# A change to a kernel

A Trainium2 kernel in Tile for eight cores. Each change is traced through the code before it is run; then its result is given, and at the end why.

## The inputs

From the reference program:

~~~python
D_MODEL = 1024
BATCH = 1
SEQ = 1024
DEPTH = 1
ML_H = 4
ML_HD = D_MODEL // 8
ML_W = ML_H * ML_HD
ML_CONV = 4
ML_CHUNK = 64
ATT_H = 8
ATT_KV = 2
ATT_HD = 64
ATT_W = ATT_H * ATT_HD
WINDOW = 128
ATT_BLOCK = WINDOW
ROPE_THETA = 10000.0
MIX_W = ML_W + ATT_W
IN_COLS = 4 * ML_W + 2 * ML_H + ATT_W + 2 * ATT_KV * ATT_HD
D_FF = 2816
FFN_CONV = 3
N_MOD = 6
RMS_EPS = 1e-6
kernel_name = "hybrid_mlstm_swa_convffn_layer"
_drawn_inputs = setup_float32
def setup_float32(seed: int = 0) -> dict:
    key = jax.random.key(0)
    ks = jax.random.split(key, 24)
    f32 = jnp.float32
    nrm = lambda k, shp, s: jax.random.normal(k, shp, f32) * s
    gain = lambda k, shp: 1.0 + 0.05 * jax.random.normal(k, shp, f32)
    L = DEPTH
    f_bias = jnp.linspace(3.0, 6.0, ML_H, dtype=f32)[None, :] + nrm(ks[7], (L, ML_H), 0.1)
    return {
        "x": nrm(ks[0], (BATCH, SEQ, D_MODEL), 1.0),
        "c": nrm(ks[1], (BATCH, D_MODEL), 1.0),
        "w_ada": nrm(ks[2], (L, D_MODEL, N_MOD * D_MODEL), 0.5 * D_MODEL ** -0.5),
        "b_ada": nrm(ks[3], (L, N_MOD * D_MODEL), 0.02),
        "pre_mix_g": gain(ks[4], (L, D_MODEL)),
        "w_in": nrm(ks[5], (L, D_MODEL, IN_COLS), D_MODEL ** -0.5),
        "ml_conv_w": nrm(ks[6], (L, ML_CONV, 2 * ML_W), ML_CONV ** -0.5),
        "ml_conv_b": nrm(ks[8], (L, 2 * ML_W), 0.02),
        "ml_i_b": nrm(ks[9], (L, ML_H), 0.1),
        "ml_f_b": f_bias,
        "ml_norm_g": gain(ks[10], (L, ML_H, ML_HD)),
        "attn_sinks": nrm(ks[11], (L, ATT_H), 1.0),
        "attn_norm_g": gain(ks[12], (L, ATT_W)),
        "w_out": nrm(ks[13], (L, MIX_W, D_MODEL), MIX_W ** -0.5),
        "post_mix_g": gain(ks[14], (L, D_MODEL)),
        "pre_ffn_g": gain(ks[15], (L, D_MODEL)),
        "w_up": nrm(ks[16], (L, D_MODEL, 2 * D_FF), D_MODEL ** -0.5),
        "ffn_conv_w": nrm(ks[17], (L, FFN_CONV, 2 * D_FF), FFN_CONV ** -0.5),
        "ffn_conv_b": nrm(ks[18], (L, 2 * D_FF), 0.02),
        "w_down": nrm(ks[19], (L, D_FF, D_MODEL), D_FF ** -0.5),
        "post_ffn_g": gain(ks[20], (L, D_MODEL)),
    }
def setup_float32(seed=0):
    import zlib
    import numpy as np
    out = dict(_drawn_inputs(seed))
    spreads = {}
    factors = {'pre_mix_g': 3.941,
     'ml_conv_b': 64.0,
     'ml_i_b': 200.0,
     'ml_norm_g': 7.908,
     'attn_sinks': 22.9,
     'attn_norm_g': 4.366,
     'post_mix_g': 4.058,
     'pre_ffn_g': 2.942,
     'ffn_conv_b': 7.449,
     'post_ffn_g': 4.208}
    for name, (base, spread) in spreads.items():
        noise = np.random.default_rng([zlib.crc32(name.encode()), seed]).standard_normal(out[name].shape)
        drawn = base * np.exp(spread * noise) if base else spread * noise
        out[name] = __import__('jax').numpy.asarray(drawn.astype(out[name].dtype))
    for name, factor in factors.items():
        out[name] = (out[name] * factor).astype(out[name].dtype)
    return out
def setup_inputs():
    return {k: jnp.asarray(v).astype(jnp.bfloat16) for k, v in setup_float32(0).items()}
~~~

## The kernel

This version passes the check below. Parts that the changes do not touch are left out, as marked.

~~~python
import math
import numpy as np
import ml_dtypes
import concourse.bass as bass
from concourse import mybir
from concourse.replica_groups import get_dma_mask_from_physical, logical_to_physical_core_id
BF = mybir.dt.bfloat16
F32 = mybir.dt.float32
I32 = mybir.dt.int32
ET = mybir.EngineType
OP = mybir.AluOpType
AF = mybir.ActivationFunctionType
AX = mybir.AxisListType
NEG = -1e30
EPS = 1e-6
LN_S = math.log(0.25 / math.sqrt(128.0))
def input_shard_spec():
    return {
        "w_down": (None, "hbm", None),
        "w_ada": (None, ("core_a", "core_b", "hbm"), None),
        "c": (None, ("core_a", "core_b", "hbm")),
    }
def _consts():
# ... lines 24 to 26 left out
    bfc[:, 0:128] = eye
    bfc[:, 128:256] = np.where(s[:, None] <= s[None, :], 0.0, NEG)
    kj = np.arange(256)[None, :]
    rel = s[:, None] + 128 - kj
# ... lines 31 to 39 left out
    for b in range(8):
        kt[b, :, 0:128] = eye
        kt[b, :, 148:276] = rope[128 * b:128 * b + 128]
        kt[b, :, 276:404] = rope[128 * b + 128:128 * b + 256]
        am = np.where(ok & (kj >= 128) if b == 0 else ok, 0.0, NEG).astype(ml_dtypes.bfloat16)
        kt[b, :, 404:532] = am.view(np.float32)
        pc = kt[b, :, 128:148]
        pc[:, 0] = 1.0 if b > 0 else 0.0
        pc[:, 1] = 1.0 if b % 2 == 0 else 0.0
        for j in range(8):
            pc[:, 2 + j] = 1.0 if 6 - j < b else 0.0
            pc[:, 10 + j] = 0.0 if 6 - j < b else NEG
    return kt.reshape(1024, 532), bfc.astype(ml_dtypes.bfloat16)
def _peer(arm, r):
    ph = logical_to_physical_core_id(arm.logical - arm.logical % 8 + r, 0)
    me = int(arm) % 128
    return dict(pid=ph % 8, routing_id=arm.pa.rid, dma_engine_mask=get_dma_mask_from_physical(me, ph))
def _from(arm, r):
    ph = logical_to_physical_core_id(arm.logical - arm.logical % 8 + r, 0)
    return bin(get_dma_mask_from_physical(ph, int(arm) % 128)).count("1")
def kernel(tc, ins, outs):
# ... lines 61 to 65 left out
    V, S, G, T = nc.vector, nc.scalar, nc.gpsimd, nc.tensor
    dep = mybir.DependencyInfo(mybir.DependencyClass.Sync, mybir.DependencyReason.DATA)
    def x2d(n):
        a = ins[n]
        return a.rearrange("o a b -> (o a) b")
    with tc.sbuf_pool(name="sb", bufs=1) as sb, tc.psum_pool(name="ps", bufs=1) as ps:
        def st(shape, dt, name, tag=None):
            return sb.tile(shape, dt, name=name, tag=tag or name)
        def pt(shape=(128, 512), dt=F32, tag="b", bufs=4, name="pb"):
            return ps.tile(list(shape), dt, name=name, tag=tag, bufs=bufs)
        def rsqrt(y, x, bias, scale=1.0):
            t = sb.tile([128, 4], F32, name="lt", tag="lt", bufs=2)[:, 0:x.shape[1]]
            S.activation(t, x, AF.Ln, bias=bias, scale=scale)
            S.activation(y, t, AF.Exp, scale=-0.5)
# ... lines 80 to 86 left out
        gath = st([128, 4, 7, 256], BF, "gath")
        warm = st([128, 512], BF, "warm")
        stf = stall[:].rearrange("p a b -> p (a b)").bitcast(F32)
        V.memset(halo1[:], 0.0)
        V.memset(halo2[:], 0.0)
        G.memset(stf[:, 1000:1862], 0.0)
        V.memset(stf[:, 0:1000], 0.0)
        V.memset(warm[:], 0.0)
        rows5 = [st([128, 128], BF, n) for n in ("ah", "al", "nMh", "nMl", "E2r")]
        for t_ in rows5:
# ... lines 97 to 102 left out
        epsc = st([128, 1], F32, "epsc")
        zr = st([4, 128], F32, "zr")
        lnS = st([128, 1], F32, "lnS")
        hxo = st([128, 8, 132], BF, "hxo")
# ... lines 107 to 110 left out
        V.memset(lnS[:], LN_S)
        V.memset(zr[:], 0.0)
        V.memset(hxo[:, :, 0:2], 0.0)
        V.memset(hxo[:, :, 130:132], 0.0)
# ... lines 115 to 120 left out
        def ld(t, src, eng=None):
            return (eng or nc.sync).dma_start(out=t, in_=src)
        with tc.manual_schedule(engines={ET.PE, ET.Activation, ET.DVE, ET.Pool, ET.SP}), \
             tc.collective(replica_groups=[list(range(8))],
# ... lines 125 to 127 left out
            A_ = nc.scalar
# ... lines 129 to 131 left out
            ld(wa1[:], wada[:, 0:2048])
            S.preload_act_table_set("natural_log_exp_and_others")
            ld(cvec[:], ins["c"].rearrange("o k -> k o"), A_)
            cb = st([128, 256], BF, "cb")
# ... lines 136 to 162 left out
            am = kt[:, 404:532].bitcast(BF)
            pc = kt[:, 128:148]
            bif = st([4, 2], BF, "bif")
            chain = []
            def bulk(t, src):
                d = ld(t, src)
                if len(chain) >= 3:
                    tc.add_manual_dep(d.ins, chain[-3].ins.name, dep, reason="pace")
                chain.append(d)
            wi = {"v": wi_v}
            def load_wi(nm, lo, n):
                t = st([128, 8, n], BF, "wi_" + nm)
                wi[nm] = t
                for i in range(n // 256):
                    bulk(t[:, :, i * 256:(i + 1) * 256], win[:, :, lo + i * 256:lo + (i + 1) * 256])
            def load_main():
                bulk(wi_v[:, 4:8, 0:256], win[:, 4:8, 1024:1280])
                bulk(wi_v[:, :, 256:512], win[:, :, 1280:1536])
                for d in chain:
                    tc.add_manual_dep(d.ins, m1mm.ins.name, dep, reason="pace")
                ld(kt[:, 0:148], d_kt[bass.ds(pid * 128, 128), 0:148])
                load_wi("k", 512, 512)
                ld(kt[:, 148:532], d_kt[bass.ds(pid * 128, 128), 148:532])
                load_wi("kv", 2568, 256)
                load_wi("a", 2056, 512)
                load_wi("q", 0, 512)
            def load_main2():
                load_wi("o", 1536, 512)
                n0 = len(chain)
                for i in range(2):
                    bulk(wa2[:, i * 2048:(i + 1) * 2048], wada[:, 2048 + i * 2048:4096 + i * 2048])
                for m in smc:
                    tc.add_manual_dep(chain[n0 - 1].ins, m.ins.name, dep, reason="pace")
                for i in (2, 3, 0, 1):
                    bulk(wo[:, 2 * i:2 * i + 2, :], wov[:, 2 * i:2 * i + 2, :])
            wa2 = st([128, 4096], BF, "wa2")
            wo = st([128, 8, 1024], BF, "wo")
            wov = x2d("w_out").rearrange("(k p) n -> p k n", p=128)
            wupv = x2d("w_up").rearrange("(k p) n -> p k n", p=128)
            wu = {}
            def load_wu(j, tag):
                n = 256 if j < 5 else 128
                t = st([128, 8, 2, n], BF, f"wu{j}", tag)
                wu[j] = t
                for gv in range(2):
                    bulk(t[:, :, gv, :], wupv[:, :, bass.ds(cc_ * 1408 + gv * 2816 + j * 256, n)])
            wd = {}
            wdv = x2d("w_down").rearrange("(k p) n -> p k n", p=128)
            def load_wd(j, tag):
                n = 4 if j < 2 else 3
                t = st([128, 4, 1024], BF, f"wd{j}", tag)
                wd[j] = t
                for i in range(0, n, 2):
                    m = min(n, i + 2)
                    bulk(t[:, i:m, :], wdv[:, 4 * j + i:4 * j + m, :])
            pw = pt(tag="y")
            def fill(t, n):
                for _ in range(n):
                    T.matmul(t, warm[:, 0:128], warm[:], start=True, stop=True)
            def warmup(n):
                fill(pw[:], n)
            warmup(5)
            ce = st([128, 1], F32, "ce")
            S.activation(ce[:], cvec[:], AF.Exp, scale=-1.0)
            V.tensor_scalar_add(ce[:], ce[:], 1.0)
            V.reciprocal(ce[:], ce[:])
            cact = st([128, 1], BF, "cact")
            V.tensor_tensor(cact[:], cvec[:], ce[:], OP.mult)
            pm = pt(tag="y")
            m1mm = None
            for j in range(16):
                mm = T.matmul(pm[:, j:j + 1], wa1[:, j * 128:(j + 1) * 128], cact[:], start=True, stop=True)
                m1mm = mm
            m1p = st([128, 16], F32, "m1p")
            V.tensor_copy(m1p[:], pm[:, 0:16])
            inc = cx.remote_dma_broadcast_einops(mod1[:], m1p[:], remote_sem=s_m1, repeat="R p f -> S p R f")
            load_main()
            ld(bif[:, 0:1], ins["ml_i_b"].rearrange("o h -> h o"), G)
            ld(bif[:, 1:2], ins["ml_f_b"].rearrange("o h -> h o"), G)
            ld(crC[0:8, :], rows("post_mix_g"), G)
            ld(crC[8:16, :], rows("pre_ffn_g"), G)
            ld(crC[16:24, :], rows("post_ffn_g"), G)
            cx.wait_inc(s_m1, inc, acquire=[mod1[:]])
            ssx = st([128, 2], F32, "ssx")
            rx = st([128, 2], F32, "rx")
            junk = st([128, 1024], BF, "junk")
            xso = st([128, 1024], BF, "xso", "S2c")
            xsh = st([128, 1024], BF, "xsh", "S2d")
            S.activation(junk[:], xo[:], AF.Square, accum_out=ssx[:, 1:2])
            rsqrt(rx[:, 1:2], ssx[:, 1:2], epsc[:], 1.0 / 1024)
            S.activation(junk[:], xh[:], AF.Square, accum_out=ssx[:, 0:1])
            pca = pt(dt=BF, shape=(128, 1024), tag="y")
            T.transpose(pca[:, 0:56], crA[:], ident[0:56, 0:56])
            cA = st([128, 56], F32, "cA")
            V.tensor_copy(cA[:], pca[:, 0:56])
            warmup(2)
            V.tensor_scalar_mul(xso[:], xo[:], rx[:, 1:2])
            rsqrt(rx[:, 0:1], ssx[:, 0:1], epsc[:], 1.0 / 1024)
            dq = st([128, 32, 128], BF, "dq", "S8")
            def build_dq(tiles, eng):
                for i in tiles:
                    for tap in range(4):
                        c_ = tap * 8 + i
                        if eng is G:
                            G.tensor_tensor(dq[:, c_, :], ident, ccol[:, c_:c_ + 1].to_broadcast([128, 128]), OP.mult)
                        else:
                            V.tensor_scalar_mul(dq[:, c_, :], ident, ccol[:, c_:c_ + 1])
            AB1 = st([128, 16], F32, "AB1")
            V.tensor_reduce(AB1[:], mod1[:].rearrange("p r f -> p f r"), AX.X, OP.add)
            V.tensor_tensor(AB1[:], AB1[:], cA[:, 8:24], OP.add)
            V.scalar_tensor_tensor(AB1[:, 8:16], AB1[:, 8:16], 1.0, cA[:, 0:8], OP.add, OP.mult)
            phs = []
            def x_t(xs_):
                for k4 in range(2):
                    ph = pt(dt=BF, shape=(128, 1024))
                    for kk in range(4):
                        k = 4 * k4 + kk
                        T.transpose(ph[:, kk * 128:(kk + 1) * 128], xs_[:, k * 128:(k + 1) * 128], ident)
                    phs.append(ph)
            x_t(xso)
            pcc = pt(dt=BF, shape=(128, 1024), tag="y")
            T.transpose(pcc[:, 0:48], crow[0:48, :], ident[0:48, 0:48])
            ccol = st([128, 48], F32, "ccol")
            V.tensor_copy(ccol[:], pcc[:, 0:48])
            hT = st([128, 8, 256], BF, "hT", "S4")
            def h_evac(own):
                for kk in range(4):
                    for k4 in range(2):
                        k = 4 * k4 + kk
                        dst = hT[:, k, own * 128:own * 128 + 128]
                        src = phs[(0 if own else 2) + k4][:, kk * 128:(kk + 1) * 128]
                        if k4 == 0:
                            V.tensor_scalar(dst, src, AB1[:, 8 + k:9 + k], AB1[:, k:k + 1], OP.mult, OP.add)
                        else:
                            S.activation(dst, src, AF.Identity, bias=AB1[:, k:k + 1], scale=AB1[:, 8 + k:9 + k])
            h_evac(1)
            build_dq((4, 5, 6, 7), G)
            V.tensor_scalar_mul(xsh[:], xh[:], rx[:, 0:1])
            pg = pt(tag="y")
            pv = pt(tag="y")
            def v_mm(n0, k):
                T.matmul(pv[:, n0 * 256:n0 * 256 + 256], hT[:, k, 128:256], wi["v"][:, k, n0 * 256:n0 * 256 + 256], start=k == 0, stop=k == 7)
            for k in (0, 4, 1, 5, 2, 6, 3, 7):
                T.matmul(pg[:, 0:8], hT[:, k, 128:256], wg[:, k, :], start=k == 0, stop=k == 7)
                v_mm(0, k)
            gsb = st([128, 8], F32, "gsb")
            V.tensor_copy(gsb[:], pg[:, 0:8])
            x_t(xsh)
            for k in range(8):
                v_mm(1, k)
            h_evac(0)
            pgT = pt(shape=(128, 4, 128), tag="y")
            for gi in (1, 0):
                T.transpose(pgT[0:4, gi, :], gsb[:, gi * 4:gi * 4 + 4], identf)
            bfc_ = st([4, 2], F32, "bfc")
            V.tensor_copy(bfc_[:], bif[:])
            row = lambda n: st([4, 128], F32, n)
            fr, fn, ir, ge, Fr, ar, Mr = (row(n) for n in ("fr", "fn", "ir", "ge", "Fr", "ar", "Mr"))
            V.tensor_scalar_add(fr[:], pgT[0:4, 1, :], bfc_[:, 1:2])
            V.scalar_tensor_tensor(fn[:], fr[:], -1.0, fr[:], OP.mult, OP.max)
            S.activation(ge[:], fn[:], AF.Exp, scale=-1.0)
            S.activation(ge[:], ge[:], AF.Ln, bias=1.0)
            V.scalar_tensor_tensor(fr[:], fr[:], 0.0, ge[:], OP.min, OP.subtract)
            V.tensor_tensor_scan(Fr[:], fr[:], zr[:], 0.0, OP.add, OP.add)
            V.tensor_scalar_add(ir[:], pgT[0:4, 0, :], bfc_[:, 0:1])
            V.tensor_tensor(ar[:], ir[:], Fr[:], OP.subtract)
            V.tensor_tensor_scan(Mr[:], ar[:], ar[:], NEG, OP.max, OP.max)
            S.preload_act_table_set("exp_and_others")
            qkT = st([128, 8, 128], BF, "qkT", "S2d")
            wie = st([128, 8, 132], BF, "pre")
            def qk_proj(base, jps=(0, 1)):
                for jp in jps:
                    pu = pt(shape=(128, 2, 256))
                    for jj in range(2):
                        qk_mm(base, jp, jj, pu)
                    qk_cp(base, jp, pu)
            def qk_mm(base, jp, jj, pu):
                j = 2 * jp + jj
                for k in range(8):
                    T.matmul(pu[:, jj, 0:131], wi["q" if base == 0 else "k"][:, k, j * 128:(j + 1) * 128], hT[:, k, 125:256], start=k == 0, stop=k == 7)
            def qk_cp(base, jp, pu):
                i = base + 2 * jp
                V.tensor_scalar_mul(wie[:, i:i + 2, 0:3], pu[:, :, 0:3], pc[:, 0:1])
                (S.copy if jp == (base == 0) else V.tensor_copy)(wie[:, i:i + 2, 3:131], pu[:, :, 3:131])
            def qk_conv(base, mm_only=False):
                pq_ = pt(shape=(128, 4, 128))
                for j in range(4):
                    i = base + j
                    T.matmul(pq_[:, j, :], crow[:], ident[:, 32 + i:33 + i].to_broadcast([128, 128]), start=True, stop=False)
                    for tap in range(4):
                        T.matmul(pq_[:, j, :], dq[:, tap * 8 + i, :], wie[:, i, tap:tap + 128], start=False, stop=tap == 3)
                if mm_only:
                    return pq_
                qk_silu(base, pq_)
            thq = []
            def qk_silu(base, pq_, both=True):
                th = sb.tile([128, 4, 128], F32, name="th", tag="rp1", bufs=1)
                S.activation(th[:], pq_[:], AF.Tanh, scale=0.5)
                if both:
                    V.scalar_tensor_tensor(qkT[:, base:base + 4, :], th[:], 1.0, pq_[:], OP.add, OP.mult)
                else:
                    thq.append(th)
            def gate_cols():
                pT_ = pt(tag="y")
                id4 = identf[0:4, 0:4]
                T.matmul(pT_[:, 12:16], Mr[:, 127:128].to_broadcast([4, 128]), id4, start=True, stop=True)
                T.matmul(pT_[:, 16:20], Fr[:, 127:128].to_broadcast([4, 128]), id4, start=True, stop=True)
                T.transpose(pT_[:, 0:4], ar[:], id4)
                T.transpose(pT_[:, 4:8], Mr[:], id4)
                T.transpose(pT_[:, 8:12], Fr[:], id4)
                return pT_
            qk_proj(4)
            S.copy(vaug[:, :, 0:128], pv[:].rearrange("p (h d) -> p h d", h=4))
            pq4 = qk_conv(4, True)
            pT_ = gate_cols()
            T.transpose(pT_[:, 256:512].bitcast(BF)[:, 0:24], crC[:], ident[0:24, 0:24])
            GC = st([128, 20], F32, "GC")
            V.tensor_copy(GC[:], pT_[:, 0:20])
            cC = st([128, 24], F32, "cC")
            acol, MF, AFt = GC[:, 0:4], GC[:, 4:12], GC[:, 12:20]
            wsb = st([128, 4], F32, "wsb")
            V.tensor_tensor(wsb[:], acol, AFt[:, 0:4], OP.subtract)
            S.activation(wsb[:], wsb[:], AF.Exp, bias=lnS[:])
            stm = st([128, 532], BF, "stm")
            V.tensor_copy(stm[:, 516:532].bitcast(F32), AFt)
            wv = st([128, 4, 129], BF, "wv")
            V.tensor_copy(ah, ar[:])
            V.tensor_tensor(al, ar[:], ah, OP.subtract)
            V.tensor_tensor(wv[:], vaug[:], wsb[:].unsqueeze(2).to_broadcast([128, 4, 129]), OP.mult)
            qk_silu(4, pq4)
            V.tensor_copy(cC[:], pT_[:, 256:512].bitcast(BF)[:, 0:24])
            pkv = pt(shape=(128, 2, 256))
            def kv_proj(i):
                for k in range(8):
                    T.matmul(pkv[:, i, :], hT[:, k, i * 128:(i + 1) * 128], wi["kv"][:, k, :], start=k == 0, stop=k == 7)
            kv_proj(0)
            kv_proj(1)
            S.copy(va[:, :, :, 0:64], pkv[:, :, 128:256].rearrange("p t (h d) -> p t h d", h=2))
            ktok = st([128, 512], BF, "ktok")
            pk = pt(dt=BF, shape=(128, 1024), tag="y")
            for h in range(4):
                T.transpose(pk[:, h * 128:(h + 1) * 128], qkT[:, 4 + h, :], ident)
            S.copy(ktok[:], pk[:, 0:512])
            def q_proj():
                pq = pt()
                for k in range(8):
                    T.matmul(pq[:, 0:256], hT[:, k, 128:256], wi["a"][:, k, len(pqs) * 256:(len(pqs) + 1) * 256], start=k == 0, stop=k == 7)
                pqs.append(pq)
# ... lines 411 to 413 left out
            for i in range(2):
                pC = pt(shape=(128, 2, 256), tag="y")
                for hh in range(2):
                    h = 2 * i + hh
                    T.matmul(pC[:, hh, 0:129], ktok[:, h * 128:(h + 1) * 128], wv[:, h, :], start=True, stop=True)
                smc.append(S.copy(stm[:, i * 258:(i + 1) * 258].rearrange("p (h d) -> p h d", h=2), pC[:, :, 0:129]))
            load_main2()
            frow = st([88, 128], BF, "frow")
            fcw = x2d("ffn_conv_w")
            def load_frow():
                for tap in range(3):
                    for gv in range(2):
                        i = (tap * 2 + gv) * 11
                        ld(frow[i:i + 11, :], fcw[tap:tap + 1, bass.ds(ccg * 1408 + gv * 2816, 1408)].rearrange("o (k p) -> (o k) p", p=128), G)
                for gv in range(2):
                    i = 66 + gv * 11
                    ld(frow[i:i + 11, :], ins["ffn_conv_b"][:, bass.ds(ccg * 1408 + gv * 2816, 1408)].rearrange("o (k p) -> (o k) p", p=128), G)
# ... lines 431 to 444 left out
            t1 = sb.tile([128, 2, 2, 64], F32, name="rp1", tag="rp1", bufs=1)
            t2 = sb.tile([128, 2, 2, 64], F32, name="rp2", tag="rp2", bufs=1)
# ... lines 447 to 452 left out
            for g in range(2):
# ... lines 454 to 456 left out
                t1 = sb.tile([128, 4, 64], F32, name="rq1", tag=f"rq1{g}", bufs=1)
                t2 = sb.tile([128, 4, 64], F32, name="rq2", tag=f"rq2{g}", bufs=1)
# ... lines 459 to 467 left out
            for i in range(2):
                T.transpose(ptk[:, i * 128:(i + 1) * 128], kr[:, i, :, :].rearrange("p g d -> p (g d)"), ident)
            S.copy(kaT[:], ptk[:, 0:256])
            psc = {}
            def masks():
                for p in range(2):
                    for g in range(2):
                        pb = pt(shape=(128, 2, 256), tag="y")
                        psc[p, g] = pb
                        T.matmul(pb[:], ident, am[:].unsqueeze(1).to_broadcast([128, 2, 256]), start=True, stop=False)
            masks()
            pu0 = pt(shape=(128, 2, 256))
            qk_mm(0, 0, 0, pu0)
            ptq = pt(dt=BF, shape=(128, 1024), tag="b")
            for i in range(4):
                T.transpose(ptq[:, i * 128:(i + 1) * 128], qr[:, i, :, :].rearrange("p g d -> p (g d)"), ident)
            qk_mm(0, 0, 1, pu0)
            S.copy(qaT[:], ptq[:, 0:512].rearrange("p (i t) -> p i t", i=4))
            nsk = st([128, 2, 4], F32, "nsk")
            V.tensor_scalar_mul(nsk[:], sink[:].rearrange("p (g i) -> p g i", g=2), -1.0)
            mx, nm, esk = (st([128, 2, 4], F32, n) for n in ("mx", "nm", "esk"))
            pr = st([128, 2, 4, 256], BF, "pr", "S4b")
            for (p, g), pb in psc.items():
                for ii in range(2):
                    T.matmul(pb[:, ii, :], qaT[64 * g:64 * g + 64, 2 * p + ii, :], kaT[64 * g:64 * g + 64, :], start=False, stop=ii == 1)
            qk_cp(0, 0, pu0)
            pu1 = pt(shape=(128, 2, 256))
            for jj in range(2):
                qk_mm(0, 1, jj, pu1)
            sAF = stall[:, :, 516:532].bitcast(F32).rearrange("p j f -> p f j")
            Ax = st([128, 4, 8], F32, "Ax")
            Mp = st([128, 4], F32, "Mp")
            flat = lambda t: t[:].rearrange("p h j -> p (h j)")
            for p in range(2):
                c2 = slice(2 * p, 2 * p + 2)
                for g in range(2):
                    V.reduce_max(mx[:, g, c2], psc[p, g][:], AX.X)
                    if (p, g) == (0, 1):
                        V.tensor_scalar_mul(wie[:, 2:4, 0:3], pu1[:, :, 0:3], pc[:, 0:1])
                    if (p, g) == (1, 1):
                        V.tensor_tensor(Sx[:, :, 0:7], sAF[:, 4:8, :], pc[:, 2:9].unsqueeze(1).to_broadcast([128, 4, 7]), OP.mult)
                    V.scalar_tensor_tensor(nm[:, g, c2], mx[:, g, c2], -0.125, nsk[:, g, c2], OP.mult, OP.min)
            V.tensor_tensor_scan(flat(Sc), flat(rst), flat(Sx), 0.0, OP.mult, OP.add)
            V.tensor_tensor(Ae[:, :, 0:7], sAF[:, 0:4, :], pc[:, 10:17].unsqueeze(1).to_broadcast([128, 4, 7]), OP.add)
            V.tensor_tensor(Ax[:], Ae[:], Sc[:], OP.add)
            V.reduce_max(Mp[:], Ax[:], AX.X)
            for p in range(2):
                for g in range(2):
                    for ii in range(2):
                        i = 2 * p + ii
                        S.activation(pr[:, g, i, :], psc[p, g][:, ii, :], AF.Exp, bias=nm[:, g, i:i + 1], scale=0.125)
                    if (p, g) == (0, 0):
                        S.copy(wie[:, 2:4, 3:131], pu1[:, :, 3:131])
            pm2 = pt()
            pq_ = qk_conv(0, True)
            pTs = st([128, 4, 2, 2, 128], BF, "pTs", "wi_kv")
            load_wu(0, None)
            load_wd(0, "wi_k")
            load_wu(1, None)
            load_wu(2, None)
            V.tensor_tensor(Ax[:], Ax[:], Mp[:].unsqueeze(2).to_broadcast([128, 4, 8]), OP.subtract)
            Axb = st([128, 4, 8], BF, "Axb")
            S.activation(Axb[:], Ax[:], AF.Exp)
            qs = {}
            def carry_i(j, eng):
                q_ = sb.tile([128, 4, 128], BF, name="qs", tag="qs", bufs=7)
                eng.tensor_tensor(q_[:], ident.unsqueeze(1).to_broadcast([128, 4, 128]), Axb[:, :, j:j + 1].to_broadcast([128, 4, 128]), OP.mult)
                qs[j] = q_
            def p_t(i, en):
                pp = pt(dt=BF, shape=(128, 1024), tag="y")
                for g in range(2):
                    for kb in range(2):
                        T.transpose(pp[:, (g * 2 + kb) * 128:(g * 2 + kb + 1) * 128], pr[:, g, i, kb * 128:(kb + 1) * 128], ident)
                if i == 1:
                    T.transpose(pp[:, 512:600], frow[:], ident[0:88, 0:88])
                (S.copy if en is S else V.tensor_copy)(pTs[:, i, :, :, :].rearrange("p g k t -> p (g k t)"), pp[:, 0:512])
                return pp
            for j in (0, 1):
                carry_i(j, G)
            p_t(0, V)
# ... lines 548 to 550 left out
            Mt = st([128, 4], F32, "Mt")
            V.tensor_tensor(Mt[:], MF[:, 0:4], Mp[:], OP.max)
            V.tensor_copy(fcol[:], pfr[:, 512:600])
            V.scalar_tensor_tensor(em2[:], MF[:, 4:8], -1.0, Mt[:], OP.mult, OP.subtract)
            V.tensor_scalar_min(em2[:], em2[:], 40.0)
            V.tensor_tensor(esk[:], nm[:], nsk[:], OP.subtract)
            qk_silu(0, pq_, False)
            po = pt()
            def o_mm(ks):
                for k in ks:
                    T.matmul(po[:], hT[:, k, 128:256], wi["o"][:, k, :], start=k == 0, stop=k == 7)
            o_mm(range(2))
            pE = pt(shape=(128, 4, 128))
            T.matmul(pE[0:4, 0, 0:1], Mp[:], identf[:, 0:1], start=True, stop=True)
            o_mm(range(2, 4))
            p_t(2, S)
# ... lines 567 to 569 left out
            Mtr = st([4, 128], F32, "Mtr")
            V.tensor_scalar_max(Mtr[:], Mr[:], Mpr[:, 0:1])
            V.tensor_scalar_mul(nMh, Mtr[:], -1.0)
            V.scalar_tensor_tensor(nMl, Mtr[:], -1.0, nMh, OP.mult, OP.subtract)
            S.activation(E2r, Mtr[:], AF.Exp, bias=Mpr[:, 0:1], scale=-1.0)
            V.scalar_tensor_tensor(qkT[:, 0:4, :], thq[0][:], 1.0, pq_[:], OP.add, OP.mult)
# ... lines 576 to 578 left out
            for j in range(32):
                T.matmul(pm2[:, j:j + 1], wa2[:, j * 128:(j + 1) * 128], cact[:], start=True, stop=True)
            m2p = st([128, 32], F32, "m2p")
            V.tensor_copy(m2p[:], pm2[:, 0:32])
# ... lines 583 to 593 left out
            DT = st([128, 4, 128], BF, "DT")
            pD = pt(shape=(128, 4, 128))
            sel = [ident[:, h:h + 1].to_broadcast([128, 128]) for h in range(4)]
            T.matmul(pD[:], ident, cmask.unsqueeze(1).to_broadcast([128, 4, 128]), start=True, stop=False)
            for h in range(4):
                for t_ in rows5[0:2]:
# ... lines 600 to 603 left out
            for h in range(4):
                T.matmul(pE[:, h, :], sel[h], rows5[4][:], start=True, stop=True)
            oat = st([128, 2, 4, 64], F32, "oat")
            rd = st([128, 2, 4], F32, "rd")
# ... lines 608 to 614 left out
            V.tensor_tensor(qE[:], qkT[:, 0:4, :], pE[:], OP.mult)
            G.tensor_scalar(em2[:], em2[:], EPS, 1e-36, OP.mult, OP.max)
            sg = st([128, 4, 128], BF, "sg")
            S.activation(sg[:], po[:].rearrange("p (h d) -> p h d", h=4), AF.Tanh, scale=0.5)
            S.preload_act_table_set("natural_log_exp_and_others")
            S.activation(DT[:], pD[:], AF.Exp, bias=lnS[:])
            ssa = st([128, 1], F32, "ssa")
# ... lines 622 to 628 left out
            for h in range(4):
                T.matmul(pS[:, h * 128:(h + 1) * 128], qkT[:, 4 + h, :], qkT[:, h, :], start=True, stop=True)
            sD = st([128, 4, 128], BF, "sD")
            cst = st([128, 4, 129], BF, "cst")
# ... lines 633 to 646 left out
            V.tensor_copy(cst[:, 0:2, :], pCs[0][:, :, 0:129])
            S.copy(cst[:, 2:4, :], pCs[1][:, :, 0:129])
            yb = [slice(0, 512), slice(512, 896), slice(896, 1024)]
            qs_ = [slice(256 * q, 256 * q + 256) for q in range(4)]
# ... lines 651 to 654 left out
            for h in range(4):
                T.matmul(pden[:, h:h + 1], sD[:, h, :], vaug[:, h, 128:129], start=True, stop=False)
                T.matmul(pden[:, h:h + 1], qE[:, h, :], cst[:, h, 128:129], start=False, stop=True)
            AB2 = st([128, 32], F32, "AB2")
            V.tensor_reduce(AB2[:], mod2[:].rearrange("p r f -> p f r"), AX.X, OP.add)
# ... lines 660 to 664 left out
            def out_mm(hf, js=range(4), qr_=range(4)):
                kq = [(hf * 4 + j, q) for j in js for q in qr_]
                for k, q in kq if hf else sorted(kq, key=lambda t: t[1]):
                    T.matmul(py[q][:], hcT[:, k, :], wo[:, k, qs_[q]], start=k == 4, stop=k == 3)
            for h in range(4):
# ... lines 670 to 676 left out
            V.scalar_tensor_tensor(d2[:], dn[:], EPS, dn[:], OP.mult, OP.mult)
            V.tensor_tensor(d2[:], d2[:], em2[:], OP.max)
            numS = st([128, 4, 128], BF, "numS")
            for h in range(4):
# ... lines 681 to 684 left out
            rsqrt(rm[:], d2[:], 0.0)
            S.copy(m2b[:], pc2[0:32, 0:128])
            V.tensor_tensor(numS[:, 2:4, :], pN[1][:, :, 0:128], sg[:, 2:4, :], OP.mult)
            for h in (0, 1, 2):
                V.tensor_scalar_mul(hcat[:, h, :], numS[:, h, :], rm[:, h:h + 1])
            for h in (3,):
                S.mul(hcat[:, h, :], numS[:, h, :], rm[:, h:h + 1])
            def gain_rows(gi, base, nb, cp):
                p_ = pt()
                for j in range(4):
                    r = base + nb * 4 + j
                    T.matmul(p_[:, j * 128:(j + 1) * 128], ident[0:32, r:r + 1].to_broadcast([32, 128]), m2b[:], start=True, stop=True)
                cp(G12[gi][:, nb * 512:(nb + 1) * 512], p_[:])
            G12 = [st([128, 1024], BF, f"G{i}") for i in range(2)]
            for jp, en in ((0, V), (1, S)):
                pth = pt(dt=BF, shape=(128, 1024))
                for j in range(2):
                    T.transpose(pth[:, j * 128:(j + 1) * 128], hcat[:, jp * 2 + j, :], ident)
                for j in range(2):
                    k = jp * 2 + j
                    (V.tensor_scalar_mul if en is V else S.mul)(hcT[:, k, :], pth[:, j * 128:(j + 1) * 128], ccol[:, 40 + k:41 + k])
            gain_rows(0, 0, 0, S.copy)
            gain_rows(0, 0, 1, V.tensor_copy)
            out_mm(0)
# ... lines 709 to 717 left out
            def sums(q, a, src, n):
                S.activation(junk[:, 0:src.shape[1]], src, AF.Square, accum_out=a[:, q:q + 1])
                if q == 0:
                    V.tensor_scalar(a[:, n:n + 1], a[:, 0:1], 1.0 / 1024, EPS, OP.mult, OP.add)
                elif q < n - 1:
                    V.scalar_tensor_tensor(a[:, n:n + 1], a[:, q:q + 1], 1.0 / 1024, a[:, n:n + 1], OP.mult, OP.add)
            def t_y(q):
                V.tensor_tensor(tt[:, qs_[q]], py[q][:], G12[0][:, qs_[q]], OP.mult)
            def t_dot(q, b):
                V.scalar_tensor_tensor(junk2[:], tt[:, qs_[q]], b, (xo if b == 2.0 else tt)[:, qs_[q]], OP.mult, OP.mult,
                                       accum_out=tx[:, int(b) - 1, q:q + 1])
            t_y(0)
# ... lines 730 to 743 left out
            V.reduce_sum(tx[:, 0, 0:1], sqp[:, 1, 0:128], AX.X)
            gain_rows(1, 24, 0, S.copy)
            V.tensor_reduce(tx2[:], tx[:], AX.X, OP.add)
            V.scalar_tensor_tensor(ss1[:], tx2[:, 0:1], ry[:], tx2[:, 1:2], OP.mult, OP.add)
# ... lines 748 to 750 left out
            dgx, dgt = (st([128, 128], BF, n) for n in ("dgx", "dgt"))
            S.preload_act_table_set("gelu_apprx_tanh_and_others")
            V.tensor_scalar_mul(dgx[:], ident, r1[:])
            V.tensor_scalar(dgt[:], ident, r1[:], ry[:], OP.mult, OP.mult)
            hlast = st([128, 8, 2], BF, "hlast")
            pf = pt()
            fill(pf[:], 13)
            def h2_evac(k, src, en):
                if en is S:
                    S.activation(hxo[:, k, 2:130], src, AF.Identity, bias=AB2[:, 8 + k:9 + k], scale=AB2[:, 16 + k:17 + k])
                else:
                    V.tensor_scalar(hxo[:, k, 2:130], src, AB2[:, 16 + k:17 + k], AB2[:, 8 + k:9 + k], OP.mult, OP.add)
            for k4 in range(4):
                ph = pt()
                for kk in range(2):
                    k = k4 * 2 + kk
                    ks = slice(k * 128, (k + 1) * 128)
                    T.matmul(ph[:, kk * 128:(kk + 1) * 128], xo[:, ks], dgx[:], start=True, stop=False)
                    T.matmul(ph[:, kk * 128:(kk + 1) * 128], tt[:, ks], dgt[:], start=False, stop=True)
                for kk in range(2):
                    h2_evac(k4 * 2 + kk, ph[:, kk * 128:(kk + 1) * 128], S if k4 % 2 else V)
            hl = V.tensor_copy(hlast[:], hxo[:, :, 128:130])
            def load_late():
                n0 = len(chain)
                load_wu(3, "wa2")
                load_wd(1, "wi_v")
                load_wu(4, "wi_a")
                load_wd(2, "wi_q")
                load_wu(5, "wi_kv")
                for d in chain[n0:n0 + 3]:
                    tc.add_manual_dep(d.ins, hl.ins.name, dep, reason="pace")
# ... lines 782 to 797 left out
            for arm in tc.SwitchCoreId([ET.Pool], n=128):
                me = arm.logical % 8
                nl = sum(_from(arm, r) for r in range(me + 1, 8))
                if nl:
                    cx.wait_inc(s_loc, nl, acquire_for_writing=[stm[:]], block_collective=True)
            aT = st([128, 2, 11, 128], BF, "aT", "wi_o")
            aTo, aTp = aT[:, 0], aT[:, 1]
            yq = [pt(tag="y") for _ in range(4)]
            def up_mm(ct, hx, pu, lo, hi):
                for gv in range(2):
                    for k in range(8):
                        T.matmul(pu[gv][:, gv, lo:hi], wu[ct // 2][:, k, gv, (ct % 2) * 128:(ct % 2) * 128 + 128], hx[:, k, lo:hi], start=k == 0, stop=k == 7)
            def act0(ct, pu):
                res = []
                for gv in range(2):
                    t0 = sb.tile([128, 128], F32, name="f0", tag="f0", bufs=6)
                    i = (4 + gv) * 11 + ct
                    S.activation(t0[:], pu[gv][:, gv, 2:130], AF.Identity, bias=fcol[:, 66 + gv * 11 + ct:67 + gv * 11 + ct], scale=fcol[:, i:i + 1])
                    res.append(t0)
                return res
            def conv(ct, pu, t0s):
                f = lambda tap, gv: fcol[:, (tap * 2 + gv) * 11 + ct:(tap * 2 + gv) * 11 + ct + 1]
                t1s, res = [], []
                def tap1(gv):
                    t1 = sb.tile([128, 128], F32, name="f1", tag="f1", bufs=4)
                    V.scalar_tensor_tensor(t1[:], pu[gv][:, gv, 1:129], f(1, gv), t0s[gv][:], OP.mult, OP.add)
                    t1s.append(t1)
                def tap0(gv):
                    t2 = sb.tile([128, 128], BF, name="f2", tag="f2", bufs=6)
                    V.scalar_tensor_tensor(t2[:], pu[gv][:, gv, 0:128], f(0, gv), t1s[gv][:], OP.mult, OP.add)
                    res.append(t2)
                for op, gv in ((tap1, 0), (tap0, 0), (tap1, 1), (tap0, 1)) if pu[0] is not pu[1] else ((tap1, 0), (tap1, 1), (tap0, 0), (tap0, 1)):
                    op(gv)
                return res
            def gate(ct, own, res, en=G):
                gg = sb.tile([128, 128], BF, name="gg", tag="gg", bufs=3)
                S.activation(gg[:], res[0][:], AF.Gelu_apprx_tanh)
                en.tensor_tensor((aTo if own else aTp)[:, ct, :], gg[:], res[1][:], OP.mult)
            def down(ct, own):
                a = aTo if own else aTp
                for nb in range(2):
                    n = 384 if own and nb else 512
                    T.matmul(yq[(0 if own else 2) + nb][:, 0:n], a[:, ct, :], wd[ct // 4][:, ct % 4, nb * 512:nb * 512 + n],
                             start=ct == 0, stop=ct == 10)
            V.scalar_tensor_tensor(hxp[:, :, 0:2], hlast[:], pc[:, 1:2], halo2[:], OP.mult, OP.add)
            V.tensor_copy(hxp[:, :, 130:132], halo1[:])
            NE = 2
            early = []
            for ct in range(NE):
                pu = pt(shape=(128, 2, 256))
                pu = [pu, pu]
                up_mm(ct, hxo, pu, 0, 130)
                early.append((ct, conv(ct, pu, act0(ct, pu))))
            V.tensor_copy(hxo[:, :, 0:2], halo1[:])
            waits = []
            pend, pendp = [], []
            for ct, r_ in early:
# ... lines 855 to 861 left out
                for w in waits:
                    gate(*w)
                waits = [(ct, True, r_), (ct, False, conv(ct, [pp, pp], t0p))]
                pend.append((ct, True))
                pendp.append((ct, False))
            KEEP, sent = 5, False
            order = []
            for ct in range(NE, 6):
                order += [(ct, False), (ct, True)]
            order += [(ct, False) for ct in range(6, 11)] + [(ct, True) for ct in range(6, 11)]
            for ct, own in order:
                last = (ct, own) == order[-1]
                pu = pt(shape=(128, 2, 256))
                pus = [pu, pt(shape=(128, 2, 256)) if last else pu]
                up_mm(ct, hxo if own else hxp, pus, 0, 130)
                t0s = act0(ct, pus)
                r_ = conv(ct, pus, t0s)
                for w in waits:
                    gate(*w)
                waits = [(ct, own, r_)]
                if len(pendp) > (0 if own and ct > 5 else 2):
                    down(*pendp.pop(0))
                elif len(pend) > (2 if ct < NE + 1 else KEEP):
                    down(*pend.pop(0))
                (pend if own else pendp).append((ct, own))
                if (ct, own) == (3, True):
                    for q in range(3):
                        V.scalar_tensor_tensor(x1[:, yb[q]], tt[:, yb[q]], ry[:], xo[:, yb[q]], OP.mult, OP.add)
                if own and ct > 5 and not pendp and not sent:
                    sent = True
                    yp = st([128, 1024], BF, "yp", "S2c")
                    V.tensor_copy(yp[:, 0:512], yq[2][:])
                    S.copy(yp[:, 512:1024], yq[3][:])
                    for arm in tc.SwitchCoreId([ET.Pool], n=128):
                        me = arm.logical % 8
                        cx.remote_dma(yr[:], yp[:], remote_sem=s_y, **_peer(arm, me ^ 1))
                        cx.wait_inc(s_y, _from(arm, me ^ 1), acquire=[yr[:]])
            gate(*waits[0], en=V)
            S.preload_act_table_set("natural_log_exp_and_others")
            yo = [yq[0], yq[1][:, 0:384], pt(tag="y", shape=(128, 128))]
            def down_q(ct, q):
                T.matmul(yo[q][:], aTo[:, ct, :], wd[ct // 4][:, ct % 4, yb[q]], start=ct == 0, stop=ct == 10)
# ... lines 904 to 925 left out
            for arm in tc.SwitchCoreId([ET.Pool], n=128):
                me = arm.logical % 8
                for q, s_ in enumerate(s_o):
                    if me:
                        cx.remote_dma(gath[:, q, me - 1, :], ob[:, qs_[q]], remote_sem=s_, **_peer(arm, 0))
                    else:
                        cx.wait_inc(s_, sum(_from(arm, r) for r in range(1, 8)), acquire=[gath[:, q, :, :]])
            with tc.If(pid == 0):
# ... lines 934 to 937 left out
~~~

## The check

Each version is built for the chip and then run in the instruction-level simulator with its race detector on. The run must end, and the outputs must be finite and agree with the reference within bounds. A version can fail by a data race, a semaphore race, a deadlock, NaN or inf, wrong values, a read of memory that it has not written, or a refusal by the build. The simulator fills memory that was never written with NaN and refuses most reads of bytes that still belong to an earlier tile. Tile gives a tile its slot at its first write; tiles of one tag take their slots in the order in which the code first writes them, while other ready work may be reordered; a deadlock over slots is found when the kernel is built.

## Change 1, to the kernel above

~~~diff
--- before.py
+++ after.py
@@ -216,9 +216,9 @@
                     m = min(n, i + 2)
                     bulk(t[:, i:m, :], wdv[:, 4 * j + i:4 * j + m, :])
             pw = pt(tag="y")
-            def fill(t, n):
+            def fill(t, n, w=512):
                 for _ in range(n):
-                    T.matmul(t, warm[:, 0:128], warm[:], start=True, stop=True)
+                    T.matmul(t[:, 0:w], warm[:, 0:128], warm[:, 0:w], start=True, stop=True)
             def warmup(n):
                 fill(pw[:], n)
             warmup(5)
@@ -255,7 +255,8 @@
             T.transpose(pca[:, 0:56], crA[:], ident[0:56, 0:56])
             cA = st([128, 56], F32, "cA")
             V.tensor_copy(cA[:], pca[:, 0:56])
-            warmup(2)
+            warmup(3)
+            fill(pw[:], 3, 128)
             V.tensor_scalar_mul(xso[:], xo[:], rx[:, 1:2])
             rsqrt(rx[:, 0:1], ssx[:, 0:1], epsc[:], 1.0 / 1024)
             dq = st([128, 32, 128], BF, "dq", "S8")
@@ -284,6 +285,7 @@
             T.transpose(pcc[:, 0:48], crow[0:48, :], ident[0:48, 0:48])
             ccol = st([128, 48], F32, "ccol")
             V.tensor_copy(ccol[:], pcc[:, 0:48])
+            fill(pw[:], 5, 128)
             hT = st([128, 8, 256], BF, "hT", "S4")
             def h_evac(own):
                 for kk in range(4):
@@ -323,11 +325,6 @@
             S.activation(ge[:], fn[:], AF.Exp, scale=-1.0)
             S.activation(ge[:], ge[:], AF.Ln, bias=1.0)
             V.scalar_tensor_tensor(fr[:], fr[:], 0.0, ge[:], OP.min, OP.subtract)
-            V.tensor_tensor_scan(Fr[:], fr[:], zr[:], 0.0, OP.add, OP.add)
-            V.tensor_scalar_add(ir[:], pgT[0:4, 0, :], bfc_[:, 0:1])
-            V.tensor_tensor(ar[:], ir[:], Fr[:], OP.subtract)
-            V.tensor_tensor_scan(Mr[:], ar[:], ar[:], NEG, OP.max, OP.max)
-            S.preload_act_table_set("exp_and_others")
             qkT = st([128, 8, 128], BF, "qkT", "S2d")
             wie = st([128, 8, 132], BF, "pre")
             def qk_proj(base, jps=(0, 1)):
@@ -342,8 +339,10 @@
                     T.matmul(pu[:, jj, 0:131], wi["q" if base == 0 else "k"][:, k, j * 128:(j + 1) * 128], hT[:, k, 125:256], start=k == 0, stop=k == 7)
             def qk_cp(base, jp, pu):
                 i = base + 2 * jp
-                V.tensor_scalar_mul(wie[:, i:i + 2, 0:3], pu[:, :, 0:3], pc[:, 0:1])
-                (S.copy if jp == (base == 0) else V.tensor_copy)(wie[:, i:i + 2, 3:131], pu[:, :, 3:131])
+                (S.copy if base or jp else V.tensor_copy)(wie[:, i:i + 2, 0:131], pu[:, :, 0:131])
+                mask3(i)
+            def mask3(i):
+                V.tensor_scalar_mul(wie[:, i:i + 2, 0:3], wie[:, i:i + 2, 0:3], pc[:, 0:1])
             def qk_conv(base, mm_only=False):
                 pq_ = pt(shape=(128, 4, 128))
                 for j in range(4):
@@ -371,7 +370,13 @@
                 T.transpose(pT_[:, 4:8], Mr[:], id4)
                 T.transpose(pT_[:, 8:12], Fr[:], id4)
                 return pT_
-            qk_proj(4)
+            qk_proj(4, (0,))
+            V.tensor_tensor_scan(Fr[:], fr[:], zr[:], 0.0, OP.add, OP.add)
+            qk_proj(4, (1,))
+            V.tensor_scalar_add(ir[:], pgT[0:4, 0, :], bfc_[:, 0:1])
+            V.tensor_tensor(ar[:], ir[:], Fr[:], OP.subtract)
+            V.tensor_tensor_scan(Mr[:], ar[:], ar[:], NEG, OP.max, OP.max)
+            S.preload_act_table_set("exp_and_others")
             S.copy(vaug[:, :, 0:128], pv[:].rearrange("p (h d) -> p h d", h=4))
             pq4 = qk_conv(4, True)
             pT_ = gate_cols()
@@ -502,9 +507,8 @@
                 c2 = slice(2 * p, 2 * p + 2)
                 for g in range(2):
                     V.reduce_max(mx[:, g, c2], psc[p, g][:], AX.X)
-                    if (p, g) == (0, 1):
-                        V.tensor_scalar_mul(wie[:, 2:4, 0:3], pu1[:, :, 0:3], pc[:, 0:1])
                     if (p, g) == (1, 1):
+                        mask3(2)
                         V.tensor_tensor(Sx[:, :, 0:7], sAF[:, 4:8, :], pc[:, 2:9].unsqueeze(1).to_broadcast([128, 4, 7]), OP.mult)
                     V.scalar_tensor_tensor(nm[:, g, c2], mx[:, g, c2], -0.125, nsk[:, g, c2], OP.mult, OP.min)
             V.tensor_tensor_scan(flat(Sc), flat(rst), flat(Sx), 0.0, OP.mult, OP.add)
@@ -517,7 +521,7 @@
                         i = 2 * p + ii
                         S.activation(pr[:, g, i, :], psc[p, g][:, ii, :], AF.Exp, bias=nm[:, g, i:i + 1], scale=0.125)
                     if (p, g) == (0, 0):
-                        S.copy(wie[:, 2:4, 3:131], pu1[:, :, 3:131])
+                        S.copy(wie[:, 2:4, 0:131], pu1[:, :, 0:131])
             pm2 = pt()
             pq_ = qk_conv(0, True)
             pTs = st([128, 4, 2, 2, 128], BF, "pTs", "wi_kv")
~~~

### Trace

1. The diff, hunk by hunk.
 - `fill` gains `w=512`; its matmul writes `t[:, 0:w]` from `warm[:, 0:w]`.
 - `warmup(2)` becomes `warmup(3)` plus `fill(pw[:], 3, 128)`; PSUM tile `pw`, tag "y".
 - `fill(pw[:], 5, 128)` is added after the `ccol` copy; `pw` lives longer.
 - Both scans, `ir`, `ar` and the table preload leave the gate block.
 - `qk_cp` copies columns 0:131 at once, then `mask3(i)` multiplies `wie[:, i:i+2, 0:3]` in place by `pc[:, 0:1]`; the engine choice alters.
 - `qk_proj(4)` is split; the moved gate lines stand between and after its halves.
 - In the max loop the mask from `pu1` at (0, 1) goes; `mask3(2)` enters at (1, 1).
 - In the exp loop `S.copy` widens to `wie[:, 2:4, 0:131]`.

2. Does the new `fill` slice legally? `pw[:]` is [128, 512] fp32, one bank of 2048 bytes. With w=128 the output is 512 bytes per partition, stationary `warm[:, 0:128]`, moving `warm[:, 0:128]`, both bf16 and zeroed by `V.memset(warm[:], 0.0)`. The later call `fill(pf[:], 13)` uses the default 512, the full bank. Every matmul has start and stop set, and nobody reads the result. This closes on those shapes.

3. Can the longer life of `pw` block tag "y" (4 slots)? In first-write order: `pw`, `pm`, `pca`, `pcc` take the four. `pg` is the fifth. At that point `pm` has been read by the `m1p` copy, `pca` by the `cA` copy, `pcc` by the `ccol` copy, and the last fill stands on the PE before the first `pg` matmul. None of these waits on `pg`. `pv` and `pgT` follow with releases already available. No cycle arises.

4. Do the moved gate lines still precede their readers? `Fr` is scanned from `fr` and `zr` after half 0 of the k projection; `ir` reads `pgT[0:4, 0, :]`; `ar` and `Mr` follow; `gate_cols` reads `Mr`, `Fr`, `ar` after all of them in the code. `pgT` stays alive past the projection, but `pu` is of tag "b", and the next "y" tile is `pT_`. Live then are at most `pgT` and `pv` among the "y" tiles, and `pv` is read by the `vaug` copy before `pT_`. Room remains. The preload of `exp_and_others` comes after the `ge` Ln and before the Tanh of `qk_silu`; the copies between need no anchor, since the Trainium skill's ScalarE page says cheap functions such as copy appear in every set.

5. `qk_cp` for base 4, jp 0: i=4. `pu[:, :, 0:131]` is written whole by `qk_mm` (16 matmuls into `pu[:, jj, 0:131]`). `S.copy` fills `wie[:, 4:6, 0:131]`, then `mask3(4)` on VectorE reads columns 0:3 of the same and rewrites them. For jp 1: i=6, the same. For base 0, jp 0: `base or jp` is 0, so VectorE copies to `wie[:, 0:2, 0:131]` and `mask3(0)` follows. The cross-engine and same-engine reads after writes come in program order, so Tile's dependency tracking supplies the waits. Input and output of the mask are identical ranges, so the partial-overlap hazard of the two-port mode does not apply. `pc[:, 0:1]` is an fp32 [128, 1] scalar in SBUF. These three calls are sound.

6. The fourth pair is base 0, jp 1, i=2, which does not go through `qk_cp`: `qk_mm(0, 1, jj, pu1)` is written out by hand. Who writes `wie[:, 2:4, 0:3]` before `mask3(2)`? The writes of `wie` so far are 4:6, 6:8 and 0:2. The loop trips run:
 - (0, 0): `reduce_max`, then `nm`.
 - (0, 1): `reduce_max`, then `nm`; the old mask from `pu1` is gone.
 - (1, 0): `reduce_max`, then `nm`.
 - (1, 1): `reduce_max`, then `mask3(2)`: VectorE reads `wie[:, 2:4, 0:3]`, 3 columns of two rows.
 The copy that should feed it, `S.copy(wie[:, 2:4, 0:131], pu1[:, :, 0:131])`, is in the next loop, at (0, 0) of the exp trips, after `mask3(2)` in the code.

7. Could scheduling put the copy first? The block is under `tc.manual_schedule` naming Activation and DVE, and Tile derives dependencies from the order in which instructions are traced. `mask3(2)` is traced first, so the copy is a writer after a reader and must wait for it. The copy also follows Exp activations on ScalarE that need `nm[:, 0, 0:1]` and its neighbour, which does not itself hold it behind (1, 1), but the write-after-read edge does. No order makes the mask consume the copied values.

8. Could the bytes have been written earlier under this name? `wie = st([128, 8, 132], BF, "pre")` is created after the gate rows, and no memset of it is printed. The left-out lines up to this point (411 to 413 and those left out between 431 and 467) sit amid state, key rotation and transposes; they cannot be inspected, but before the change these columns were written by the `pu1` mask that is now deleted, and the copy covered only 3:131. So printed lines show no earlier writer of those six elements per partition.

9. What the read yields: the bytes are either NaN fill or an earlier tile's data if tag "pre" was used before. The product is stored back. Afterwards `S.copy` overwrites columns 0:131 with raw values, so `qk_conv(0, True)` would take finite but unmasked halos. On core 0, where `pc[:, 0]` is 0.0, the three columns before the sequence start would no longer be zeroed, so values would also be at risk there. That consequence lies behind the read.

10. Is the widened copy itself sound? `pu1[:, :, 0:131]` is fully written, and `pu1` in tag "b" stays live until that copy, as before. The removed VectorE reader of `pu1` only loosens things. `qk_conv(0, True)` reads all four i after it.

11. Weighing: the fills, slots, moved scans and the three `qk_cp` calls hold. The fault is order inside the hand-written fourth pair: the mask is traced before its source copy. It is met on every schedule, and first as a read of never-written (or foreign) bytes of `wie`. A NaN report is the near alternative since the fill is NaN, and unmasked halos on core 0 would come after. The forecast is failure by an uninitialised read.

Verdict before the run: it reads memory that it has not written, or goes out of bounds (chance of passing: 3 in 100).

### Result

The version read memory that it had not written, or went out of bounds.

~~~text
concourse.bass_interp.WorkerFailure: Worker process crashed during simulation: 1 (exit code 1), 2 (exit code 1), 3 (exit code 1), 4 (exit code 1), 5 (exit code 1), 6 (exit code 1), 7 (exit code 1), 8 (exit code 1)
Worker 1 raised RuntimeError: Attempt to read data for sbuf tensor pre_374 (id: 74) accessed memory that's uninitialized
(The other workers' errors are in this exception's `raised`, and on stderr.)
~~~

## Trying a fix

Steps 6 and 7 found it: tensor `pre_374` (id 74), reported by worker 1, is `wie`, of tag "pre". `mask3(2)` reads `wie[:, 2:4, 0:3]` uninitialised. The mask must follow the widened `S.copy` and precede `qk_conv(0, True)`.

~~~diff
--- before.py
+++ after.py
@@ -509,5 +509,4 @@
                     V.reduce_max(mx[:, g, c2], psc[p, g][:], AX.X)
                     if (p, g) == (1, 1):
-                        mask3(2)
                         V.tensor_tensor(Sx[:, :, 0:7], sAF[:, 4:8, :], pc[:, 2:9].unsqueeze(1).to_broadcast([128, 4, 7]), OP.mult)
                     V.scalar_tensor_tensor(nm[:, g, c2], mx[:, g, c2], -0.125, nsk[:, g, c2], OP.mult, OP.min)
@@ -523,4 +522,5 @@
                     if (p, g) == (0, 0):
                         S.copy(wie[:, 2:4, 0:131], pu1[:, :, 0:131])
+                        mask3(2)
             pm2 = pt()
             pq_ = qk_conv(0, True)
~~~

The copy now writes all 131 columns before VectorE masks three of them, and the conv matmuls read both results. VectorE gains a wait on ScalarE, but that copy needs only `nm` values and `pu1`, which are produced earlier, so no cycle forms. No tile or slot is added. The other three pairs already copy before masking. The remaining risk is a second fault in the fills or moved gate lines, which the crash may have hidden. Chance of passing: 92 in 100.

The patched version passed the check.

The run bears out the order of copy, then mask, for rows 2:4, and the patch cures the fault. The try says that the copy needs `nm` values; the copy itself reads only `pu1`, and the `nm` values are needed by the two Exp activations before it on ScalarE. The single wide copy and the in-place mask both stay. Given up is the mask's early place among the maxima: VectorE now reaches it after `Mp` and waits there for the ScalarE copy. The fills and the moved gate lines passed only as part of the whole, and the patched version was not run on a chip.

## Why change 1 failed

The rule that decides the case is in the message: a read such as this one needs an earlier write. The order is in the code. Before the change no such order was needed: the mask read `pu1`, already written by `qk_mm`, and the copy covered the separate columns 3:131, so either could come first.

A chip would be harmed as well (not run): the copy lands last and leaves columns 0:3 unmasked, so where `pc[:, 0]` is 0.0 the convolution takes halo values that should have been zeroed.

The trace in hindsight. The forecast was right. Steps 6 and 7 decided it: the mask's only feeder is traced later, and the dependency keeps it later.

Step 4 is loose in "`pv` is read by the `vaug` copy before `pT_`": that is the order in the code, but no printed dependency makes the ScalarE copy finish before the PE writes `pT_`. Its conclusion stands: `pT_` is the eighth first write over four slots, and `pw`, `pm`, `pca` and `pcc` are done with by then, so `pT_` finds a free slot beside `pg`, `pv` and `pgT`.

Step 8 rested partly on the left-out lines, 411 to 413 and those left out between 431 and 467; the message settles that doubt. Step 9's unmasked halos are a consequence of the same fault; in the patched version the mask follows the copy, so they are gone.

To carry over. When a mask that read a PSUM source is changed to work in place on its SBUF destination, find the copy that fills those bytes for every call, including pairs written out by hand outside the helper, and check that it stands earlier in the code.
